# A change to a kernel

A Trainium2 kernel in raw Bass. Each change is traced through the code before it is run; then its result is given, and at the end why.

## The inputs

From the reference program:

~~~python
D_MODEL = 1024
BATCH = 1
SEQ = 512
DEPTH = 2
GROUP_WIDTH = 256
MIX_WIDTH = 4 * GROUP_WIDTH
Q_BLOCK = 128
EPS = 1e-6
D_FF = 2816
A_HEADS = 4
A_HEAD_DIM = 64
IDX_HEADS = 8
IDX_DIM = 32
TOPK_MAX = 256
REL_BUCKETS = 32
REL_MAX_DIST = 128
B_HEADS = 4
B_KEY_DIM = 32
B_VAL_DIM = 64
B_GATE_RANK = 16
B_GATE_TAU = 16.0
B_CHUNK = 64
C_CHANNELS = 256
C_KERNEL = 31
D_HEADS = 4
D_Q_RANK = 256
D_KV_RANK = 128
D_NOPE = 64
D_ROPE = 32
D_V = 64
D_QK = D_NOPE + D_ROPE
ROPE_THETA = 10000.0
IN_WIDTHS = (
    A_HEADS * A_HEAD_DIM, A_HEADS * A_HEAD_DIM, A_HEADS * A_HEAD_DIM,
    IDX_HEADS * IDX_DIM, IDX_DIM, IDX_HEADS,
    B_HEADS * B_KEY_DIM, B_HEADS * B_KEY_DIM, B_HEADS * B_VAL_DIM,
    B_GATE_RANK, B_HEADS * B_VAL_DIM,
    2 * C_CHANNELS,
    D_Q_RANK, D_KV_RANK, D_ROPE,
)
IN_WIDTH = sum(IN_WIDTHS)
N_EVEN = (DEPTH + 1) // 2
N_ODD = DEPTH // 2
HEAD_DIM = 64
ATT_HEADS = D_MODEL // (2 * HEAD_DIM)
ATT_WIDTH = ATT_HEADS * HEAD_DIM
ATT_BLOCK = 128
def setup_inputs(seed=0):
    out = dict(first_inputs(seed))
    for name, value in second_inputs(seed + 1).items():
        if name != "x":
            out[name + "_2"] = value
    return out
def setup_inputs(seed=0):
    import zlib
    import numpy as np
    out = dict(_drawn_inputs(seed))
    spreads = {}
    factors = {'a_q_norm': 6.361,
     'a_k_norm': 6.045,
     'd_qa_norm': 6.422,
     'd_kva_norm': 2.993,
     'd_q_norm': 6.984,
     'd_k_norm': 7.126,
     's5_a_re_2': 200.0,
     'rg_conv_b_2': 4.158,
     'rg_b_r_2': 64.0,
     'rg_b_i_2': 42.476,
     's5_a_im_2': 56.68,
     's5_log_dt_2': 60.368,
     's5_b_re_2': 64.0,
     's5_b_im_2': 64.0,
     's5_c_re_2': 64.0,
     's5_c_im_2': 64.0}
    for name, (base, spread) in spreads.items():
        noise = np.random.default_rng([zlib.crc32(name.encode()), seed]).standard_normal(out[name].shape)
        drawn = base * np.exp(spread * noise) if base else spread * noise
        out[name] = __import__('jax').numpy.asarray(drawn.astype(out[name].dtype))
    for name, factor in factors.items():
        out[name] = (out[name] * factor).astype(out[name].dtype)
    return out
~~~

## The kernel

This version passes the check below. Parts that the changes do not touch are left out, as marked.

~~~python
import math
from itertools import count
import numpy as np
import concourse.bass as bass
from concourse import mybir
from contextlib import ExitStack
F32 = mybir.dt.float32
F32R = mybir.dt.float32r
I32 = mybir.dt.int32
ALU = mybir.AluOpType
ACT = mybir.ActivationFunctionType
AX = mybir.AxisListType
P = 128
SEQ = 512
TB = SEQ // P
D = 1024
KD = D // P
FF = 2816
NF = FF // P
DEPTH = 2
# ... lines 21 to 23 left out
TOPK = min(256, SEQ // 4)
A_HEADS, A_DIM = 4, 64
IDX_HEADS, IDX_DIM = 8, 32
B_HEADS, B_KEY, B_VAL, B_CHUNK, B_RANK = 4, 32, 64, 64, 16
NCH = SEQ // B_CHUNK
# ... lines 29 to 31 left out
E_HEADS, E_DIM, E_ROPE = 8, 64, 16
# ... lines 33 to 35 left out
S5_Q = 4
GQ = SSM_G // S5_Q
LRU_TAPS = 4
# ... lines 39 to 125 left out
ROWS2 = [("rg_conv_b_2", 8), ("rg_b_r_2", 8), ("rg_b_i_2", 8), ("rg_lam_2", 8),
         ("rg_conv_w_2", 8 * LRU_TAPS)]
# ... lines 128 to 134 left out
RL, NRL = row_starts(LAYER_ROWS)
R2, NR2 = row_starts([("layers", DEPTH * NRL)] + ROWS2)
NR3 = DEPTH * TAPS * 2
Z_LABELS = ["cg0", "ca0", "cg1", "ca1", "br0", "br1", "iq0", "iq1", "ik", "misc", "aq0", "aq1", "ak0", "ak1", "dcq0", "dcq1",
            "dckv", "bq", "bk"]
# ... lines 140 to 145 left out
IDX_UNITS = [(tb, h) for tb in (3, 2, 1) for h in range(IDX_HEADS)]
Z_IDX = [0] * 10 + [3] * 6 + [2] * 3
# ... lines 148 to 154 stand in the diff
assert len(Z_TAPS) == len(Z_ROUNDS) == NZU and sum(Z_TAPS) == 2 * TAPS
Z_SEQ = []
_left = list(IDX_UNITS)
# ... lines 158 to 188 left out
class Stage:
# ... lines 190 to 192 left out
    def after(self):
        n = len(self.loads)
        return (self.units + n, self.splits + 1, self.results + self.result, self.ffns + self.is_ffn,
                [self.slots[q] + sum(l for m, l in enumerate(self.loads) if self.slot(m) == q) for q in range(SLOTS)])
    def slot(self, n):
        return (self.units + n) % SLOTS
    def loaded(self, n):
        q = self.slot(n)
        return 16 * (self.slots[q] + sum(l for m, l in enumerate(self.loads[:n + 1]) if self.slot(m) == q))
    def last_in(self, slots):
        return self.units + max(n for n in range(len(self.loads)) if self.slot(n) in slots) + 1
STAGES, _before = {}, (0, 0, 0, 0, [0] * SLOTS)
for _n in [(_k, _l) for _l in range(DEPTH) for _k in ("ffn1", "in", "out", "ffn2")] + [
        ("out", "even"), ("ffn", "even"), ("in", "odd"), ("out", "odd"), ("ffn", "odd")]:
    _ffn = _n[0].startswith("ffn")
    _loads = Z_LOADS if _n[0] == "in" and _n[1] != "odd" else [1] * (UNITS if _ffn else 2 * KD if _n[0] == "in" else KD)
    STAGES[_n] = Stage(_before, _loads, _n[0] != "in", _ffn)
# ... lines 210 to 217 left out
def pairs_to(t, j):
    return sum(4 if u in LATE_TURNS else 3 for u in range(t)) + j
def last_pairs_to(t):
    return sum(u not in LATE_TURNS for u in range(t)) + 1
# ... lines 222 to 224 left out
MEAN_M = DOWN_BANKS.index(MEAN_BANK)
FIN_BANKS = (0, 2, 5, 4)
# ... lines 227 to 233 stand in the diff
class Sem:
    def __init__(self, h, per, start):
        self.h, self.per, self.start = h, per, start
    def by(self, layer, k):
        return self.start + layer * self.per + k
# ... lines 239 to 241 left out
def program(nc, I, out):
    ctx = ExitStack()
    with ctx:
# ... lines 245 to 261 left out
        col2 = sb("col2", [P, NR2])
# ... lines 263 to 271 left out
        arena = sb("arena", [P, 46, SEQ])
# ... lines 273 to 285 left out
        pb = [ctx.enter_context(nc.psum_tensor(f"bank{i}", [P, SEQ], F32)) for i in range(8)]
        bias_dram = nc.dram_tensor("bias_by_distance", [A_HEADS, BIAS_N], F32, kind="Internal")
        def C(name):
            a, w = CONST_COLS[name]
            if a >= CONST_W - PRO_W:
                a -= CONST_W - PRO_W
                return arena[:, 12:14, :].rearrange("p t c -> p (t c)")[:, a:a + w]
            return cst[:, a:a + w]
        def T(n):
            return arena[:, n, :]
# ... lines 296 to 311 left out
        t_ab, t_qe, t_kdt, t_um = 23, 44, 42, 9
        t_o, t_osq, t_or = [10, 20], [39, 41], [2, 36]
# ... lines 314 to 321 left out
        def Sst(c):
            return scratch[:, (c - 1) // 2, ((c - 1) % 2) * 256:((c - 1) % 2) * 256 + 256]
# ... lines 324 to 329 left out
        b_values = arena[:, t_bv:t_bv + 2, :].rearrange("p t c -> p (t c)").rearrange("p (b c) -> p b c", b=TB)
# ... lines 331 to 336 left out
        e_q, e_k, e_v, e_u, e_cos, e_sin = 0, 4, 8, 12, 16, 17
# ... lines 338 to 352 left out
        rope_t = [T(32), T(33)]
# ... lines 354 to 361 left out
        spc = sb("spc", [P, 8, KD])
# ... lines 363 to 367 left out
        xpad = arena[:, 0:9, :].rearrange("p t c -> p (t c)")[:, 0:KD * (LRU_TAPS - 1 + SEQ)].rearrange(
# ... lines 369 to 411 left out
        top_max = sem("top_max", 3 * TOPK // 8)
        top_rep = sem("top_rep", 3 * TOPK // 8)
# ... lines 414 to 424 left out
        y_conv = sem("y_conv", 2)
# ... lines 426 to 434 left out
        u_msk = sem("u_msk", NCH - 1)
        s_ready = sem("s_ready", NCH - 1)
        at_ps = sem("at_ps", TB)
        at_sb = sem("at_sb", 2 * TB)
        o_ps = sem("o_ps", 2)
        o_sq = sem("o_sq", 2)
        on_ps = sem("on_ps", 2)
        on_ln = sem("on_ln", 2)
        on_r = sem("on_r", 2)
        o_n = sem("o_n", 2)
        y_b = sem("y_b", 2)
# ... lines 446 to 473 left out
        par = sem("par")
        par_act = sem("par_act")
        cd_ps = sem("cd_ps")
        cd_sb = sem("cd_sb")
        x_pow = sem("x_pow", 12)
# ... lines 479 to 499 left out
        rot_ps = sem("rot_ps")
        rot_s = sem("rot_s")
        rot_c = sem("rot_c")
        rot_ready = sem("rot_ready")
# ... lines 504 to 508 left out
        pad_zero = sem("pad_zero")
# ... lines 510 to 513 left out
        sp_step = sem("sp_step")
# ... lines 515 to 801 left out
        def pe_z(pe, st):
            ni = 0
            for n, t in enumerate(Z_SEQ):
# ... lines 805 to 843 left out
                else:
                    pe.e.wait_ge(mn_ln.h, mn_ln.by(pe.l, 6))
                    for q in range(Z_TOK):
# ... lines 847 to 850 left out
                        for r in range(2):
                            k = 2 * q + r
                            for tb in range(TB):
                                cols = slice(tb * P, (tb + 1) * P)
# ... lines 855 to 871 left out
                nc.tensor.matmul(bank, C("blk64"), T(t_zsq[i]), start=True, stop=True).then_inc(mn_ps.h, 1)
# ... lines 873 to 906 left out
        def pe_mixers(pe):
# ... lines 908 to 910 left out
            for i in range(8 + 1):
# ... lines 912 to 930 left out
                if i == 1:
# ... lines 932 to 935 left out
                    for tb in range(TB):
# ... lines 937 to 950 left out
                if i == 6:
                    pe.e.wait_ge(dr_s.h, dr_s.by(pe.l, 5))
                    pe.e.wait_ge(conv_sq.h, conv_sq.by(pe.l, 2))
# ... lines 954 to 978 stand in the diff
                if i < U:
                    ops["ready"](pe, i)
# ... lines 981 to 1012 left out
                if u >= 0 and u % 8 == 7:
# ... lines 1014 to 1017 left out
                    for tb in range(TB):
# ... lines 1019 to 1030 left out
            return T(t_bm[BM.index(u) % 3])[:, 0:(tb + 1) * P], 0
        def hyb_v(m, h, b):
            t = t_dv if m == "D" else t_av
# ... lines 1034 to 1045 stand in the diff
                eng.e.wait_ge(dh_ready.h, dh_ready.by(eng.l, h + 1))
                eng.e.wait_ge(dn_x.h, dn_x.by(eng.l, 5 + h))
            if m == "A" and h == 0 and tb == 0:
                eng.e.wait_ge(mn_x.h, mn_x.by(eng.l, 4))
                eng.e.wait_ge(pro_sb.h, 4 + 2 + A_HEADS)
            if u in BM:
                eng.e.wait_ge(att_bm.h, att_bm.by(eng.l, BM.index(u) + 1))
# ... lines 1053 to 1058 left out
        E_UNITS = [("E", h, tb) for h in range(E_HEADS) for tb in range(TB)]
        e_vv = arena[:, e_v:e_v + 4, :]
        def even_qk(m, h):
            r = 64 * (h % 2)
            return T(e_q + h // 2)[r:r + 64, :], T(e_k + h // 2)[r:r + 64, :]
        def even_ready(eng, u):
            if u == 0:
                eng.e.wait_ge(glu_sb.h, 4)
            m, h, tb = E_UNITS[u]
            if tb == 0 and h % 2 == 0:
                eng.e.wait_ge(rot_ready.h, 2 * (h // 2) + 2)
            if u == 0:
                eng.e.wait_ge(ez_sb.h, len(E_Z))
        EVEN = dict(qk=even_qk, mask=lambda m, h, tb, u: (C("lnmult")[:, SEQ - (tb + 1) * P:], 0),
                    v=lambda m, h, b: e_vv[:, b, h * E_DIM:(h + 1) * E_DIM], ready=even_ready)
        def pe_even(pe, norms):
            inc = [0, 0]
            nz = 0
            for t in E_SEQ:
# ... lines 1078 to 1123 left out
                elif t[0] == "v":
# ... lines 1125 to 1130 left out
                    for g in range(GQ):
                        cols = slice(g * S5_N, (g + 1) * S5_N)
# ... lines 1133 to 1217 left out
        def _(e):
# ... lines 1219 to 1260 left out
            pe_out(pe, STAGES["out", "even"], Y_EVEN, att_free)
# ... lines 1262 to 1265 left out
            pe_out(pe, STAGES["out", "odd"], Y_ODD, lambda pe, m: None)
            pe_mean(pe, post_turn(2), 2)
            pe_ffn(pe, STAGES["ffn", "odd"], n + 3)
            pe_mean(pe, post_turn(3), 3)
            for n in range(2 * TB):
                q, tb = n // TB, n % TB
# ... lines 1272 to 1278 left out
        def act_squares(act, n):
            nc.scalar.preload_act_table_set(LN_EXP)
            for k in range(KD):
                act.e.wait_ge(x_ready.h, n * KD + (k + 1))
                nc.scalar.activation(T(SQ + k), x[:, k, :], ACT.Square).then_inc(sq_done.h, 1)
        def act_norm(act, n, st=None):
            act_squares(act, n)
            act.e.wait_ge(norm_ps.h, turn(n) + 1)
            nc.scalar.activation(T(RT), pb[MEAN_BANK][:, :], ACT.Ln, bias=C("eps")).then_inc(norm_ln.h, 1)
# ... lines 1288 to 1295 stand in the diff
            if n == 0:
                act_units(act, st, 0, 2)
            else:
                for j, k in enumerate(order):
# ... lines 1300 to 1302 left out
                    nc.scalar.activation(xn_hi[:, k, :], x[:, k, :], ACT.Identity, scale=g(k)).then_inc(xn_hi_ready.h, 1)
                    nc.scalar.activation(T(SQ + j), x[:, k, :], ACT.Square).then_inc(sq_done.h, 1)
# ... lines 1305 to 1309 left out
            nc.scalar.activation(gain_r, gain_r, ACT.Exp, scale=-0.5).then_inc(norm_r.h, 1)
            if n == 0:
                for k in range(KD):
                    nc.scalar.activation(xn_hi[:, k, :], x[:, k, :], ACT.Identity, scale=g(k)).then_inc(xn_hi_ready.h, 1)
                for h in range(A_HEADS):
                    act.e.wait_ge(pro_ps.h, KD + 4 + 2 + h + 1)
                    nc.scalar.activation(bias[:, h, :], pb[4 + h][:, :], ACT.Copy).then_inc(pro_sb.h, 1)
                act_units(act, st, 2, 4)
            nc.scalar.preload_act_table(ACT.Silu if st.is_ffn else ACT.Gelu_apprx_tanh)
        def chunk_hi(st, k):
            return (z_hi if st in Z_STAGES else xn_hi)[:, k, :]
        def split_unit(slot):
            nc.scalar.activation(w_hi[:, slot, :, :].rearrange("p k c -> p (k c)"), wunit[:, slot, :], ACT.Copy).then_inc(u_hi.h, 1)
# ... lines 1323 to 1346 left out
        def rstd(act, src, dst, ln, r, k):
            nc.scalar.activation(dst, src, ACT.Ln, bias=C("eps")[0:dst.shape[0], :]).then_inc(ln.h, 1)
            act.e.wait_ge(ln.h, ln.by(act.l, k))
            nc.scalar.activation(dst, dst, ACT.Exp, scale=-0.5).then_inc(r.h, 1)
# ... lines 1351 to 1362 left out
        def act_z(act, st):
# ... lines 1364 to 1367 left out
            for n, t in enumerate(Z_SEQ):
# ... lines 1369 to 1377 left out
                elif t[0] == "iw":
                    act.e.wait_ge(z_ps.h, z_ps.by(act.l, 1))
                    nc.scalar.activation(wA, bank[:, 0:32], ACT.Copy,
                                         scale=float((IDX_DIM * IDX_HEADS) ** -0.5)).then_inc(z_sb.h, 1)
                elif t[0] == "z":
# ... lines 1383 to 1392 left out
                    else:
                        f = {"br": ACT.Silu, "cg": ACT.Sigmoid}.get(label[:2], ACT.Copy)
                        scale = float(B_KEY ** -0.5) if label == "bq" else 1.0
# ... lines 1396 to 1427 left out
        def act_mixers(act):
            for i in range(8 + 1):
                if i < 8:
# ... lines 1431 to 1434 left out
                    if i in (4, 5):
                        nc.scalar.activation(T(t_hsq[i % 2])[64:96, :], T(t_kpe)[64:96, :], ACT.Square)
                    nc.scalar.activation(T(t_hsq[i % 2])[0:w, :], pb[i % 2][0:w, :], ACT.Square).then_inc(dh_sq.h, 1)
                    nc.scalar.activation(T(t_hraw[i % 2])[0:w, :], pb[i % 2][0:w, :], ACT.Copy).then_inc(dh_sq.h, 1)
                if i >= 1:
# ... lines 1440 to 1445 left out
                    rstd(act, pb[2][0:D_QK, :], T(t_hr[u % 2])[0:D_QK, :], dn_ln, dn_r, u + 1)
                if i == 1:
                    act.e.wait_ge(kt_ps.h, kt_ps.by(act.l, 1))
                    nc.scalar.activation(T(t_kdt), pb[7][:, :], ACT.Copy).then_inc(kt_sb.h, 1)
                if i == 2:
                    for q in range(2):
                        act.e.wait_ge(dv_ps.h, dv_ps.by(act.l, q + 1))
                        act.e.wait_ge(g_exp.h, g_exp.by(act.l, 4))
                        nc.scalar.activation(T(t_dv + q), pb[4 + q][:, :], ACT.Copy).then_inc(dv_sb.h, 1)
                if i == 4:
                    for ct in range(2):
                        act.e.wait_ge(conv.h, conv.by(act.l, TAPS * (ct + 1)))
                        nc.scalar.activation(T(t_csq[ct]), T(t_hc[ct]), ACT.Square).then_inc(conv_sq.h, 1)
                if i == 7:
                    act.e.wait_ge(mn_ps.h, mn_ps.by(act.l, 7))
                    rstd(act, pb[3][:, :], T(t_cr), mn_ln, mn_r, 7)
            act.e.wait_ge(mn_x.h, mn_x.by(act.l, 11))
            for ct in range(2):
                nc.scalar.activation(y[:, 4 + ct, :], T(t_hc[ct]), ACT.Silu).then_inc(y_conv.h, 1)
# ... lines 1465 to 1476 stand in the diff
                if first:
                    first(act, i)
                if i < U:
# ... lines 1480 to 1484 left out
                    nc.scalar.activation(p_buf(units, i)[:, 0:N], pb[(0, 1, 4)[i % 3]][:, 0:N], ACT.Exp,
                                         bias=nmax[:, c:c + 1], accum_out=psum_[:, c:c + 1]).then_inc(att_exp.h, 1)
                u = i - 4
                if 0 <= u < U:
# ... lines 1489 to 1495 left out
                    nc.scalar.activation(o_buf(units, p)[:, a:a + 64], pb[6 + u % 2][:, a:a + 64], ACT.Identity,
                                         scale=rsum[:, u % 4:u % 4 + 1]).then_inc(att_on.h, 1)
                u = i - 6
                if u >= 0 and u % 8 == 7:
                    act.e.wait_ge(att_y.h, att_y.by(act.l, u // 8 + 1))
                    o = pb[5][:, :]
                    nc.scalar.activation(xn_hi[:, ytile(u // 8), :], o, ACT.Copy).then_inc(xn_hi_ready.h, 1)
                    nc.scalar.activation(y[:, ytile(u // 8), :], o, ACT.Copy).then_inc(y_att.h, 1)
                if 6 <= i < 10:
                    mixed(act, i - 6)
                    k = order[i - 6]
                    nc.scalar.activation(xn_hi[:, k, :], y[:, k, :], ACT.Copy).then_inc(xn_hi_ready.h, 1)
# ... lines 1508 to 1512 left out
        def act_units(act, st, a, b):
            for n in range(a, b):
                act.e.wait_ge(u_in[st.slot(n)].h, st.loaded(n))
# ... lines 1516 to 1530 stand in the diff
            act.e.wait_ge(par.h, 3)
            nc.scalar.activation(pow_e, pow_e, ACT.Exp).then_inc(par_act.h, 1)
            act.e.wait_ge(par.h, 9)
            nc.scalar.activation(c_sin, c_fr, ACT.Sin, scale=TWO_PI).then_inc(par_act.h, 1)
            nc.scalar.activation(c_cos, c_f2, ACT.Sin, scale=TWO_PI).then_inc(par_act.h, 1)
            act.e.wait_ge(par.h, 15)
            nc.scalar.activation(pow_s, pow_s, ACT.Sin, scale=TWO_PI).then_inc(par_act.h, 1)
            nc.scalar.activation(pow_c, pow_c, ACT.Sin, scale=TWO_PI).then_inc(par_act.h, 1)
# ... lines 1539 to 1541 left out
            for t in E_SEQ:
                if t[0] == "z":
# ... lines 1544 to 1552 left out
                    if n == "v":
                        act.e.wait_ge(q_pow.h, 3 * S5_Q)
                        nc.scalar.activation(e_vv[:, 2 * c:2 * c + 2, (b % 2) * 256:(b % 2 + 1) * 256],
                                             bank[:, :].rearrange("p (q c) -> p q c", q=2), ACT.Copy).then_inc(ez_sb.h, 1)
                    else:
                        dst = T(dict(u=e_u, q=e_q, k=e_k)[n] + i)
# ... lines 1559 to 1562 left out
                        nc.scalar.activation(dst, src, ACT.Copy,
                                             scale=float(E_DIM ** -0.5) if n == "q" else 1.0).then_inc(ez_sb.h, 1)
# ... lines 1565 to 1603 left out
        def act_post(act, m, st):
            nc.scalar.preload_act_table_set(LN_EXP)
            for k in range(KD):
# ... lines 1607 to 1610 left out
                nc.scalar.activation(T(SQ + k), down_bank(k), ACT.Square).then_inc(sq_done.h, 1)
# ... lines 1612 to 1614 left out
            nc.scalar.activation(T(RT2), T(RT2), ACT.Exp, scale=-0.5).then_inc(norm_r.h, 1)
        def act_gates(act, b):
            for g in range(2):
                for m in (2 * b, 2 * b + 1):
                    act.e.wait_ge(og_ps.h, 4 * b + 2 * g + m % 2 + 1)
                    bcol = R2["rg_b_i_2" if g else "rg_b_r_2"] + m
                    nc.scalar.activation(T((o_i if g else o_r) + m), pb[4 + 2 * g + m % 2][:, :], ACT.Sigmoid,
                                         bias=col2[:, bcol:bcol + 1]).then_inc(og_sb.h, 1)
        def act_decay(act, half):
            act.e.wait_ge(og_sb.h, 2 * KD // 2 * (half + 1))
            act.e.wait_ge(sp_step.h, SP_STEPS)
            ks = range(LRU_HALF * half, LRU_HALF * (half + 1))
            for k in ks:
                if half:
                    act.e.wait_ge(o_b.h, k - LRU_HALF + 1)
                nc.scalar.activation(o_fac[k % LRU_HALF], T(o_r + k), ACT.Tanh, scale=spc[:, 7, k:k + 1]).then_inc(o_th.h, 1)
            for k in ks:
                act.e.wait_ge(o_th.h, k + 1)
                nc.scalar.activation(T(o_r + k), T(o_r + k), ACT.Exp, scale=spc[:, 7, k:k + 1]).then_inc(o_a.h, 1)
        def act_sqrt(act, half):
            for k in range(LRU_HALF * half, LRU_HALF * (half + 1)):
# ... lines 1636 to 1643 stand in the diff
                act_units(act, st, n + 4, min(n + 5, 2 * KD))
                if n in GATES_AT:
# ... lines 1646 to 1654 left out
            for k in range(KD):
# ... lines 1656 to 1658 left out
                nc.scalar.activation(xn_hi[:, k, :], T(o_xc + k), ACT.Copy).then_inc(xn_hi_ready.h, 1)
                act_units(act, then, k + 2, min(k + 3, SLOTS))
            act_units(act, then, SLOTS, KD)
            act_units(act, STAGES["ffn", "odd"], 0, 2)
# ... lines 1663 to 1801 left out
        def dve_units(dve, st, a, b):
            for n in range(a, b):
                dve.e.wait_ge(u_hi.h, st.units + n + 1)
                split_rest(st.slot(n))
# ... lines 1806 to 1827 left out
        TOP_N = TOPK // 8
        def dve_top(dve, first, end):
            for nt in range(first, min(end, 3 * TOP_N)):
                tb, r = 3 - nt // TOP_N, nt % TOP_N
                if r:
                    dve.e.wait_ge(top_rep.h, top_rep.by(dve.l, nt))
                else:
                    dve.e.wait_ge(idx_mask.h, idx_mask.by(dve.l, 4 - tb))
                nc.vector.max(m8, score(tb)).then_inc(top_max.h, 1)
                dve.e.wait_ge(top_max.h, top_max.by(dve.l, nt + 1))
                nc.vector.match_replace(score(tb), m8, score(tb), SENTINEL).then_inc(top_rep.h, 1)
                if r == TOP_N - 1:
                    dve.e.wait_ge(top_rep.h, top_rep.by(dve.l, nt + 1))
                    nc.vector.tensor_scalar(score(tb), score(tb), 0.9 * SENTINEL, NEG, ALU.is_gt, ALU.mult).then_inc(top_done.h, 1)
# ... lines 1842 to 1856 left out
        def dve_z_gate(dve):
# ... lines 1858 to 1868 left out
            mid = b[:, :, B_CHUNK // 2 - 1:B_CHUNK // 2].to_broadcast([P, NCH, B_CHUNK])
            end = b[:, :, B_CHUNK - 1:B_CHUNK].to_broadcast([P, NCH, B_CHUNK])
# ... lines 1871 to 1886 left out
        def dve_z(dve, st):
            ni = nc_ = nt = 0
            for n in range(2, NZU):
                dve_units(dve, st, n, n + 1)
# ... lines 1891 to 1896 left out
                    dve_z_gate(dve)
                dve_z_norm(dve, Z_NORMED.get(n, ()))
# ... lines 1899 to 1905 stand in the diff
            nc.vector.tensor_tensor(um, pb[6 + c % 2][:, 0:256], C("headblk"), ALU.mult).then_inc(u_msk.h, 1)
            dve.e.wait_ge(u_msk.h, u_msk.by(dve.l, c + 1))
            if c == 0:
                dve.e.sem_inc(s_ready.h, 1)
            else:
                dve.e.wait_ge(s_ready.h, s_ready.by(dve.l, c))
                nc.vector.scalar_tensor_tensor(out=Sst(c + 1), in0=Sst(c), scalar=glast[:, c:c + 1], in1=um,
                                               op0=ALU.mult, op1=ALU.add).then_inc(s_ready.h, 1)
        def dve_inside(dve, tb):
            dve.e.wait_ge(at_ps.h, at_ps.by(dve.l, tb + 1))
            for q in range(2):
# ... lines 1917 to 1919 left out
                nc.vector.tensor_tensor(att_diag[r, tb, :, r], src, tri, ALU.mult).then_inc(at_sb.h, 1)
        def dve_mixers(dve):
            for n, (e_, t) in enumerate(((T(t_qe), t_bq), (W(w_e1), t_bq), (W(w_e2), t_bk))):
# ... lines 1923 to 1930 left out
            for i in range(8 + 1):
# ... lines 1932 to 1960 left out
                if 1 <= i < NCH:
# ... lines 1962 to 1964 left out
                if i == 7:
                    dve.e.wait_ge(mn_r.h, mn_r.by(dve.l, 7))
                    for ct in range(2):
# ... lines 1968 to 1979 stand in the diff
                                               in1=T(t_or[pr]), op0=ALU.mult, op1=ALU.mult).then_inc(o_n.h, 1)
        def dve_attention(dve, units, st, order, then, first=None):
            U = len(units)
            for i in range(U + 2):
# ... lines 1984 to 2007 left out
                if 15 <= i < 15 + SLOTS:
                    dve_units(dve, st, i - 15, i - 14)
# ... lines 2010 to 2041 left out
        def dve_even(dve):
            V = nc.vector
            ts, tt, stt = V.tensor_scalar, V.tensor_tensor, V.scalar_tensor_tensor
# ... lines 2045 to 2047 left out
                return c.unsqueeze(1).to_broadcast([P, 2 * S5_L, SSM_G])
            def wide(c):
                return c.unsqueeze(2).to_broadcast([P, SSM_G, SSM_C])
# ... lines 2051 to 2056 stand in the diff
            done(2)
            tt(pw, powers, steps(c_ard), ALU.mult).then_inc(par.h, 1)
            ts(c_t1, c_th, float(1 / (2 * math.pi)), None, ALU.mult).then_inc(par.h, 1)
            done(4)
            ts(c_n, c_t1, MAGIC, None, ALU.add).then_inc(par.h, 1)
            done(5)
            ts(c_n, c_n, MAGIC, None, ALU.subtract).then_inc(par.h, 1)
# ... lines 2064 to 2066 left out
            ts(c_t2, c_fr, 0.25, None, ALU.is_gt).then_inc(par.h, 1)
            done(8)
            stt(c_f2, c_fr, 0.25, c_t2, ALU.add, ALU.subtract).then_inc(par.h, 1)
            tt(pa, powers, steps(c_fr), ALU.mult).then_inc(par.h, 1)
            done(10)
            ts(pow_c, pow_a, MAGIC, None, ALU.add).then_inc(par.h, 1)
            done(11)
            ts(pow_c, pow_c, MAGIC, None, ALU.subtract).then_inc(par.h, 1)
            done(12)
            tt(pow_s, pow_a, pow_c, ALU.subtract).then_inc(par.h, 1)
            done(13)
# ... lines 2078 to 2084 stand in the diff
            tt(c_nim, c_r, c_sin, ALU.mult).then_inc(par.h, 1)
            tt(c_den, c_are, c_are, ALU.mult).then_inc(par.h, 1)
            tt(c_t1, c_aim, c_aim, ALU.mult).then_inc(par.h, 1)
# ... lines 2088 to 2090 left out
            V.reciprocal(c_den, c_den).then_inc(par.h, 1)
# ... lines 2092 to 2103 left out
            ts(c_sfre, c_fre, C("sgn")[:, 0:1], None, ALU.mult).then_inc(par.h, 1)
            done(30)
            ts(c_sfim, c_fim, C("sgn")[:, 0:1], None, ALU.mult).then_inc(par.h, 1)
# ... lines 2107 to 2111 left out
            tt(b2, bb, wide(c_sfre), ALU.mult).then_inc(par.h, 1)
            tt(t2, ba, wide(c_fim), ALU.mult).then_inc(par.h, 1)
            done(34)
# ... lines 2115 to 2121 stand in the diff
            for i in range(S5_Q):
                gs = slice(GQ * i, GQ * (i + 1))
# ... lines 2124 to 2126 left out
                tt(xq, ar, v1, ALU.mult).then_inc(x_pow.h, 1)
                if i:
                    dve.e.wait_ge(x_pow.h, 3 * i)
                tt(s5_xt, ai, v2, ALU.mult).then_inc(x_pow.h, 1)
                dve.e.wait_ge(x_pow.h, 3 * i + 2)
                tt(xq, xq, s5_xt, ALU.add).then_inc(x_pow.h, 1)
            ts(c_t1, c_fr, float(S5_L), None, ALU.mult).then_inc(par.h, 1)
            done(41)
            ts(c_n, c_t1, MAGIC, None, ALU.add).then_inc(par.h, 1)
            done(42)
            ts(c_n, c_n, MAGIC, None, ALU.subtract).then_inc(par.h, 1)
# ... lines 2138 to 2145 left out
            ts(s5_cos, s5_sin, MAGIC, None, ALU.add).then_inc(par.h, 1)
            done(46)
            ts(s5_cos, s5_cos, MAGIC, None, ALU.subtract).then_inc(par.h, 1)
# ... lines 2149 to 2151 left out
            ts(s5_cos, s5_sin, 0.25, None, ALU.is_gt).then_inc(par.h, 1)
# ... lines 2153 to 2162 left out
            for q in range(2):
                red = (T(45), W(10))[q]
                if q == 0:
                    V.tensor_copy(ang, T(e_pos).bitcast(I32)).then_inc(tab.h, 1)
                    dve.e.wait_ge(tab.h, next(tab_n))
                    ts(ang, ang, C("freq"), None, ALU.mult).then_inc(tab.h, 1)
                    dve.e.wait_ge(tab.h, next(tab_n))
                    ts(rnd, ang, float(1 / (2 * math.pi)), MAGIC, ALU.mult, ALU.add).then_inc(tab.h, 1)
                    dve.e.wait_ge(tab.h, next(tab_n))
                else:
                    ts(rnd, ang, float(1 / (2 * math.pi)), 0.25, ALU.mult, ALU.add).then_inc(tab.h, 1)
                    dve.e.wait_ge(tab.h, next(tab_n))
                    ts(rnd, rnd, MAGIC, None, ALU.add).then_inc(tab.h, 1)
                    dve.e.wait_ge(tab.h, next(tab_n))
                ts(rnd, rnd, MAGIC, None, ALU.subtract).then_inc(tab.h, 1)
                dve.e.wait_ge(tab.h, next(tab_n))
                stt(red, rnd, -C1, ang, ALU.mult, ALU.add).then_inc(tab.h, 1)
                dve.e.wait_ge(tab.h, next(tab_n))
                stt(red, rnd, -C2, red, ALU.mult, ALU.add).then_inc(tab.h, 1)
                dve.e.wait_ge(tab.h, next(tab_n))
                stt(red, rnd, -C3, red, ALU.mult, ALU.add).then_inc(tab.h, 1)
                dve.e.wait_ge(tab.h, next(tab_n))
                if q:
                    ts(red, red, float(np.float32(math.pi / 2)), None, ALU.add).then_inc(tab.h, 1)
                    dve.e.wait_ge(tab.h, next(tab_n))
                lim = float(np.nextafter(np.float32(math.pi), np.float32(0)))
                ts(red, red, lim, -lim, ALU.min, ALU.max).then_inc(tab.h, 1)
                dve.e.wait_ge(tab.h, next(tab_n))
# ... lines 2191 to 2194 left out
            def rotated(i):
                a0, (a1, a2) = s5_h[i], s5_a[i % 2]
# ... lines 2197 to 2203 stand in the diff
                    dve.e.wait_ge(q_pow.h, 3 * S5_Q)
                tt(a0, pb[2 + i % 2][:, :], s5_cos[:, i, :], ALU.mult).then_inc(s5_rot.h, 1)
# ... lines 2206 to 2212 left out
                for g in range(GQ):
                    cols = slice(g * S5_N, (g + 1) * S5_N)
                    r = c_r8[:, GQ * i + g:GQ * i + g + 1].to_broadcast([P, S5_N])
                    ins = V.tensor_tensor_scan(a1[:, cols], r, a0[:, cols], 0.0, ALU.mult, ALU.add)
# ... lines 2217 to 2219 left out
                tt(a2, a1, s5_sin[:, i, :], ALU.mult).then_inc(s5_g.h, 1)
            for i in range(S5_Q):
# ... lines 2222 to 2252 stand in the diff
            dve.e.wait_ge(sp_step.h, next(sp_n))
            tt(S[3], S[1], S[3], ALU.mult).then_inc(sp_step.h, 1)
            dve.e.wait_ge(sp_step.h, next(sp_n))
            tt(S[4], S[3], S[3], ALU.mult).then_inc(sp_step.h, 1)
            dve.e.wait_ge(sp_step.h, next(sp_n))
            ts(S[5], S[4], 1 / 19, None, ALU.mult).then_inc(sp_step.h, 1)
            dve.e.wait_ge(sp_step.h, next(sp_n))
            for o in (17, 15, 13, 11, 9, 7, 5, 3):
                stt(S[5], S[5], 1 / o, S[4], ALU.add, ALU.mult).then_inc(sp_step.h, 1)
                dve.e.wait_ge(sp_step.h, next(sp_n))
            stt(S[5], S[5], 1.0, S[3], ALU.add, ALU.mult).then_inc(sp_step.h, 1)
            dve.e.wait_ge(sp_step.h, next(sp_n))
            ts(S[2], S[2], 0.0, None, ALU.max).then_inc(sp_step.h, 1)
            dve.e.wait_ge(sp_step.h, next(sp_n))
            stt(S[6], S[5], 2.0, S[2], ALU.mult, ALU.add).then_inc(sp_step.h, 1)
            dve.e.wait_ge(sp_step.h, next(sp_n))
# ... lines 2269 to 2274 stand in the diff
                    dve.e.wait_ge(cv.h, LRU_TAPS * (k + 1))
                    tt(xpad[:, k, 0:SEQ], T(o_r + k), T(o_r + k), ALU.mult).then_inc(o_a2.h, 1)
                for k in range(LRU_HALF * half, LRU_HALF * (half + 1)):
                    dve.e.wait_ge(o_a2.h, k + 1)
                    fac = o_fac[k % LRU_HALF]
                    stt(fac, xpad[:, k, 0:SEQ], 1.0, fac, ALU.add, ALU.mult).then_inc(o_q.h, 1)
            def scans(half):
# ... lines 2282 to 2284 left out
                for k in range(LRU_HALF * half, LRU_HALF * (half + 1)):
# ... lines 2286 to 2289 left out
                    V.tensor_tensor_scan(T(o_xc + k), T(o_r + k), T(o_i + k), 0.0, ALU.mult, ALU.add).then_inc(o_h.h, 1)
            st = STAGES["in", "odd"]
            dve.e.wait_ge(norm_r.h, turn(3 * DEPTH + 2) + 1)
            for n in range(2 * KD):
                k = n
                dve.e.wait_ge(unit_ps.h, st.units + n + 1)
                dst = xpad[:, n, LRU_TAPS - 1:] if n < KD else T(o_gel + n - KD)
# ... lines 2297 to 2408 left out
        def pool_mixers(pool):
# ... lines 2410 to 2421 left out
            for pr in range(2):
                pool.e.wait_ge(o_n.h, o_n.by(pool.l, pr + 1))
                nc.gpsimd.tensor_tensor(y[:, 2 + pr, :], T(t_o[pr]), T(t_br[pr]), ALU.mult).then_inc(y_b.h, 1)
# ... lines 2425 to 2434 left out
        def pool_even(pool):
            G = nc.gpsimd
# ... lines 2437 to 2443 stand in the diff
                qm = s5_qm[:, gs, :].rearrange("p g (t c) -> p g t c", c=SSM_C)
                d1, d2 = [T(t).rearrange("p (g c) -> p g c", c=SSM_C)[:, gs, :].unsqueeze(2).to_broadcast([P, GQ, S5_L, SSM_C])
# ... lines 2446 to 2452 left out
            for i in range(8):
                t = T((e_q if i % 2 == 0 else e_k) + i // 2)
                pool.e.wait_ge(rot_ps.h, i + 1)
                tt(t, t, T(e_cos), ALU.mult).then_inc(rot_c.h, 1)
# ... lines 2457 to 2460 left out
        def pool_odd(pool):
            st = STAGES["in", "odd"]
# ... lines 2463 to 2506 left out
    I = {n[3:]: nc.dram_tensor(n, a.shape, mybir.dt.from_np(a.dtype), kind="ExternalInput").ap()
         for n, a in arrays.items()}
# ... lines 2509 to 2512 left out
~~~

## The check

Each version is built for the chip and then run in the instruction-level simulator with its race detector on. The run must end, and the outputs must be finite and agree with the reference within bounds. A version can fail by a data race, a semaphore race, a deadlock, NaN or inf, wrong values, a read of memory that it has not written, or a refusal by the build. The simulator fills memory that was never written with NaN and refuses most reads of bytes that still belong to an earlier tile. The race detector takes semaphore waits and drains, with what follows from them, as order. Queue order serves between TensorE's matmuls and transposes, except in the row-tile case below; on another engine it does not order a compute instruction's write after an earlier compute instruction's read, whatever the distance. It also counts as data races, when nothing orders them, two engines on one PSUM bank and 32-partition quadrant, reads included; two matmuls from different row tiles of one tiling mode into one bank and quadrant; and two Pool instructions in which different Q7 cores both read or both write the same 16 partitions, the cores being counted from each operand's start partition. A wait on an engine's compute instruction covers its earlier compute instructions. Most reads of SBUF or PSUM bytes last written under another tensor's name are refused, padding included.

## Change 1, to the kernel above

~~~diff
--- before.py
+++ after.py
@@ -148,7 +148,7 @@
 Z_TAPS = [0] * 4 + [6] * 8 + [4] * 2 + [3] * 2 + [0] * 7
 Z_ROUNDS = [0] * 14 + [1] * 2 + [3, 2, 2, 2, 2, 3, 5]
 Z_MEANS = {"dcq0": (0, 1), "dcq1": (2, 3), "dckv": (4,), "bq": (5,)}
-Z_RSTD = {"dcq1": (0,), "dckv": (1,), "bq": (2, 3), "bk": (4, 5)}
+Z_RSTD = {"dcq1": (0, 1), "dckv": (2, 3), "bq": (4, 5)}
 Z_NORMED = {18: (0,), 19: (1,), 20: (2, 3), 21: (4, 5), 22: (6,)}
 MEAN_BANKS = (5, 6, 7, 4, 5, 6)
 assert len(Z_IDX) == len(Z_LABELS) and sum(Z_IDX) == len(IDX_UNITS)
@@ -227,7 +227,7 @@
 IN_BANKS = (0, 2, 1, 3)
 Z_STAGES = [STAGES["in", _l] for _l in range(DEPTH)]
 E_HALF = [(STAGES["out", "even"].slot(0) // 2 + _b) % 2 for _b in range(len(E_BLOCKS) + 2)]
-Y_HYB, Y_EVEN, Y_ODD = [2, 3, 4, 5, 6, 7, 0, 1], [4, 5, 6, 7, 0, 1, 2, 3], list(range(KD))
+Y_HYB, Y_EVEN, Y_ODD = [4, 5, 2, 3, 6, 7, 0, 1], [4, 5, 6, 7, 0, 1, 2, 3], list(range(KD))
 X1 = (1 + 3 * DEPTH) * KD
 IDX_POS = [n for n, t in enumerate(Z_SEQ) if t[0] == "idx"]
 N_ROW_DMAS = len(ROWS1) + DEPTH * (len(LAYER_ROWS) + 3) + len(ROWS2) + 1 + 4
@@ -954,25 +954,25 @@
                     nc.tensor.matmul(pb[3][:, :], C("mean256"), T(t_csq[0]), start=True, stop=False)
                     nc.tensor.matmul(pb[3][:, :], C("mean256"), T(t_csq[1]), start=False, stop=True).then_inc(mn_ps.h, 1)
             pe.e.wait_ge(dh_sq.h, dh_sq.by(pe.l, 16))
+            pe.e.wait_ge(at_sb.h, at_sb.by(pe.l, 2 * TB))
             for pr in range(2):
                 for tb in range(TB):
-                    pe.e.wait_ge(at_sb.h, at_sb.by(pe.l, 2 * (tb + 1)))
                     for q in range(2):
                         h = 2 * pr + q
-                        nc.tensor.matmul(pb[pr][64 * q:64 * q + 64, tb * P:(tb + 1) * P], b_values[:, tb, h * B_VAL:(h + 1) * B_VAL],
+                        nc.tensor.matmul(pb[4 + pr][64 * q:64 * q + 64, tb * P:(tb + 1) * P], b_values[:, tb, h * B_VAL:(h + 1) * B_VAL],
                                          att_diag[:, tb, h, :], start=(tb == 0), stop=False, skip_group_check=True)
             for pr in range(2):
                 for c in range(1, NCH):
                     cols = slice(c * B_CHUNK, (c + 1) * B_CHUNK)
                     pe.e.wait_ge(s_ready.h, s_ready.by(pe.l, c))
-                    mm = nc.tensor.matmul(pb[pr][:, cols], Sst(c)[:, pr * P:(pr + 1) * P], T(t_qe)[:, cols],
+                    mm = nc.tensor.matmul(pb[4 + pr][:, cols], Sst(c)[:, pr * P:(pr + 1) * P], T(t_qe)[:, cols],
                                           start=False, stop=True, skip_group_check=True)
                 mm.then_inc(o_ps.h, 1)
-            pe_out_mean(pe, 0)
         def pe_out_mean(pe, pr):
-            pe.e.wait_ge(o_sq.h, o_sq.by(pe.l, pr + 1))
-            pe.e.wait_ge(u_msk.h, u_msk.by(pe.l, NCH - 1))
-            nc.tensor.matmul(pb[6 + pr][:, :], C("blk64"), T(t_osq[pr]), start=True, stop=True).then_inc(on_ps.h, 1)
+            pe.e.wait_ge(o_sq.h, o_sq.by(pe.l, 2))
+            if pr:
+                pe.e.wait_ge(on_ln.h, on_ln.by(pe.l, 1))
+            nc.tensor.matmul(pb[5][:, :], C("blk64"), T(t_osq[pr]), start=True, stop=True).then_inc(on_ps.h, 1)
         def pe_attention(pe, units, ops):
             U = len(units)
             for i in range(U + 6):
@@ -1034,12 +1034,13 @@
             v = arena[:, t:t + 2, :].rearrange("p t c -> p (t c)").rearrange("p (b c) -> p b c", b=TB)
             return v[:, b, h * 64:(h + 1) * 64]
         def hyb_ready(eng, u):
-            if u == 1:
-                pe_out_mean(eng, 1)
+            if u in (3, 5):
+                pe_out_mean(eng, (u - 3) // 2)
             if u == 2:
+                eng.e.wait_ge(o_sq.h, o_sq.by(eng.l, 1))
                 eng.e.wait_ge(dn_ln.h, dn_ln.by(eng.l, 8))
                 eng.e.wait_ge(mn_ln.h, mn_ln.by(eng.l, 7))
-            if u == 3:
+            if u == 8:
                 eng.e.wait_ge(on_ln.h, on_ln.by(eng.l, 2))
             m, h, tb = HYB_UNITS[u]
             if m == "D" and tb == 0:
@@ -1288,8 +1289,9 @@
             act.e.wait_ge(norm_ln.h, turn(n) + 1)
             nc.scalar.activation(T(RT), T(RT), ACT.Exp, scale=-0.5).then_inc(norm_r.h, 1)
             if st:
-                nc.scalar.preload_act_table(ACT.Sigmoid)
                 for k in range(KD):
+                    if k == KD - 1:
+                        nc.scalar.preload_act_table(ACT.Sigmoid)
                     act.e.wait_ge(xn_ready.h, XN_READY[n] + k + 1)
                     nc.scalar.activation(chunk_hi(st, k), xn[:, k, :], ACT.Copy).then_inc(xn_hi_ready.h, 1)
         def act_late_norm(act, n, st, g, order=tuple(range(KD))):
@@ -1465,12 +1467,13 @@
             nc.scalar.preload_act_table_set(LN_EXP)
             for pr in range(2):
                 act.e.wait_ge(o_ps.h, o_ps.by(act.l, pr + 1))
-                nc.scalar.activation(T(t_osq[pr]), pb[pr][:, :], ACT.Square)
-                nc.scalar.activation(T(t_o[pr]), pb[pr][:, :], ACT.Copy).then_inc(o_sq.h, 1)
+                nc.scalar.activation(T(t_osq[pr]), pb[4 + pr][:, :], ACT.Square)
+                nc.scalar.activation(T(t_o[pr]), pb[4 + pr][:, :], ACT.Copy).then_inc(o_sq.h, 1)
         def hyb_out_factor(act, i):
-            if i in (1, 2):
-                act.e.wait_ge(on_ps.h, on_ps.by(act.l, i))
-                rstd(act, pb[6 + i - 1][:, :], T(t_or[i - 1]), on_ln, on_r, i)
+            if i in (4, 6):
+                pr = (i - 4) // 2
+                act.e.wait_ge(on_ps.h, on_ps.by(act.l, pr + 1))
+                rstd(act, pb[5][:, :], T(t_or[pr]), on_ln, on_r, pr + 1)
         def act_attention(act, units, ytile, st, order, mixed, then, first=None):
             U = len(units)
             for i in range(U + 6):
@@ -1516,15 +1519,17 @@
                 split_unit(st.slot(n))
         def hyb_mixed(act, n):
             if n < 2:
-                act.e.wait_ge(y_b.h, y_b.by(act.l, n + 1))
+                act.e.wait_ge(y_conv.h, y_conv.by(act.l, n + 1))
             else:
-                act.e.wait_ge(y_conv.h, y_conv.by(act.l, n - 1))
+                act.e.wait_ge(y_b.h, y_b.by(act.l, n - 1))
         def even_mixed(act, n):
             act.e.wait_ge(y_ssm.h, n + 1)
         TWO_PI = 6.283185
         def act_even(act):
             act.e.wait_ge(pro_sb.h, 2 + 4)
             nc.scalar.activation(c_dt, c_ldt, ACT.Exp).then_inc(par_act.h, 1)
+            act.e.wait_ge(sp_step.h, 2)
+            nc.scalar.activation(spc[:, 1, :], spc[:, 0, :], ACT.Exp, scale=-1.0).then_inc(par_act.h, 1)
             act.e.wait_ge(par.h, 2)
             nc.scalar.activation(c_r, c_ard, ACT.Exp).then_inc(par_act.h, 1)
             nc.scalar.activation(c_r8, c_ard, ACT.Exp, scale=float(S5_L)).then_inc(par_act.h, 1)
@@ -1636,8 +1641,6 @@
                 act.e.wait_ge(o_q.h, k + 1)
                 nc.scalar.activation(o_fac[k % LRU_HALF], o_fac[k % LRU_HALF], ACT.Sqrt, scale=-1.0).then_inc(o_sqrt.h, 1)
         def act_odd(act):
-            act.e.wait_ge(sp_step.h, 2)
-            nc.scalar.activation(spc[:, 1, :], spc[:, 0, :], ACT.Exp, scale=-1.0).then_inc(par_act.h, 1)
             act.e.wait_ge(pad_zero.h, 1)
             st, then = STAGES["in", "odd"], STAGES["out", "odd"]
             for n in range(2 * KD):
@@ -1899,7 +1902,9 @@
                 dve_top(dve, nt, nt + Z_ROUNDS[n])
                 nt += Z_ROUNDS[n]
         HEAD_TOP = sum(Z_ROUNDS)
-        HEAD_PART = 2
+        HEAD_ROUNDS = [2, 2, 1, 1, 1, 1, 1, 1, 1]
+        HEAD_END = HEAD_TOP + sum(HEAD_ROUNDS)
+        END_ROUNDS = 4
         def dve_chunk(dve, c):
             dve.e.wait_ge(u_ps.h, u_ps.by(dve.l, c + 1))
             um = Sst(1) if c == 0 else T(t_um)[:, (c % 2) * 256:(c % 2) * 256 + 256]
@@ -1968,12 +1973,15 @@
                         col = RL["c_norm"] + ct
                         nc.vector.scalar_tensor_tensor(out=T(t_hc[ct]), in0=T(t_hc[ct]), scalar=cur[:, col:col + 1], in1=T(t_cr),
                                                        op0=ALU.mult, op1=ALU.mult).then_inc(mn_x.h, 1)
-                top = HEAD_TOP + i * HEAD_PART
-                dve_top(dve, top, top + HEAD_PART)
-            dve_top(dve, top + HEAD_PART, 3 * TOP_N)
+                top = HEAD_TOP + sum(HEAD_ROUNDS[:i])
+                dve_top(dve, top, top + HEAD_ROUNDS[i])
+            dve_top(dve, HEAD_END, HEAD_END + END_ROUNDS)
         def hyb_out_norm(dve, i):
-            if i in (2, 3):
-                pr = i - 2
+            if i >= 2:
+                top = HEAD_END + END_ROUNDS + i - 2
+                dve_top(dve, top, top + 1)
+            if i in (5, 7):
+                pr = (i - 5) // 2
                 col = RL["b_out_norm"]
                 dve.e.wait_ge(on_r.h, on_r.by(dve.l, pr + 1))
                 nc.vector.scalar_tensor_tensor(out=T(t_o[pr]), in0=T(t_o[pr]), scalar=cur[:, col:col + 1],
@@ -2051,6 +2059,13 @@
             powers = C("powers").unsqueeze(2).to_broadcast([P, 2 * S5_L, SSM_G])
             pa, ps, pc, pw = [t.rearrange("p (i g) -> p i g", g=SSM_G) for t in (pow_a, pow_s, pow_c, pow_e)]
             dve.e.wait_ge(pro_sb.h, 2 + 4)
+            sp_n = count(1)
+            lam = col2[:, R2["rg_lam_2"]:R2["rg_lam_2"] + KD]
+            S = [spc[:, i, :] for i in range(8)]
+            ts(S[2], lam, -1.0, None, ALU.mult).then_inc(sp_step.h, 1)
+            dve.e.wait_ge(sp_step.h, next(sp_n))
+            tt(S[0], lam, S[2], ALU.max).then_inc(sp_step.h, 1)
+            dve.e.wait_ge(sp_step.h, next(sp_n))
             dve.e.wait_ge(par_act.h, 1)
             tt(c_th, c_aim, c_dt, ALU.mult).then_inc(par.h, 1)
             tt(c_ard, c_are, c_dt, ALU.mult).then_inc(par.h, 1)
@@ -2078,7 +2093,7 @@
             ts(pow_c, pow_s, 0.25, None, ALU.is_gt).then_inc(par.h, 1)
             done(14)
             stt(pow_c, pow_s, 0.25, pow_c, ALU.add, ALU.subtract).then_inc(par.h, 1)
-            dve.e.wait_ge(par_act.h, 6)
+            dve.e.wait_ge(par_act.h, 7)
             tt(c_nre, c_r, c_cos, ALU.mult).then_inc(par.h, 1)
             done(16)
             ts(c_nre, c_nre, 1.0, None, ALU.subtract).then_inc(par.h, 1)
@@ -2115,7 +2130,7 @@
             tt(b1, b1, t1, ALU.add).then_inc(par.h, 1)
             done(36)
             tt(b2, b2, t2, ALU.subtract).then_inc(par.h, 1)
-            dve.e.wait_ge(par_act.h, 8)
+            dve.e.wait_ge(par_act.h, 9)
             tt(T(e_ar), pow_e, pow_c, ALU.mult).then_inc(par.h, 1)
             tt(T(e_ai), pow_e, pow_s, ALU.mult).then_inc(par.h, 1)
             done(40)
@@ -2197,7 +2212,7 @@
                 dve.e.wait_ge(v_ps.h, i + 1)
                 if i == 0:
                     dve.e.wait_ge(tab_sin.h, 2)
-                    dve.e.wait_ge(par_act.h, 3)
+                    dve.e.wait_ge(par_act.h, 4)
                 if i == 1:
                     dve.e.wait_ge(tab_sin.h, 4)
                 if i == 2:
@@ -2222,31 +2237,7 @@
                 rotated(i)
             state(S5_Q - 1)
             dve.e.wait_ge(q_pow.h, 3 * S5_Q)
-            for i in range(8 + 1):
-                if i < 8:
-                    dve.e.wait_ge(rot_ps.h, i + 1)
-                    if i >= 2:
-                        dve.e.wait_ge(rot_ready.h, i - 1)
-                    tt(rope_t[i % 2], pb[2 + 2 * (i % 2)][:, :], T(e_sin), ALU.mult).then_inc(rot_s.h, 1)
-                if i >= 1:
-                    u = i - 1
-                    t = T((e_q if u % 2 == 0 else e_k) + u // 2)
-                    dve.e.wait_ge(rot_s.h, u + 1)
-                    dve.e.wait_ge(rot_c.h, u + 1)
-                    tt(t, t, rope_t[u % 2], ALU.add).then_inc(rot_ready.h, 1)
-        def dve_odd(dve):
-            V = nc.vector
-            ts, tt, stt = V.tensor_scalar, V.tensor_tensor, V.scalar_tensor_tensor
-            dve_units(dve, STAGES["in", "odd"], 2, 4)
-            V.memset(xpad[:, :, 0:LRU_TAPS - 1], 0.0).then_inc(pad_zero.h, 1)
-            sp_n = count(1)
-            lam = col2[:, R2["rg_lam_2"]:R2["rg_lam_2"] + KD]
-            S = [spc[:, i, :] for i in range(8)]
-            ts(S[2], lam, -1.0, None, ALU.mult).then_inc(sp_step.h, 1)
-            dve.e.wait_ge(sp_step.h, next(sp_n))
-            tt(S[0], lam, S[2], ALU.max).then_inc(sp_step.h, 1)
-            dve.e.wait_ge(sp_step.h, next(sp_n))
-            dve.e.wait_ge(par_act.h, 9)
+            dve.e.wait_ge(par_act.h, 2)
             ts(S[3], S[1], 2.0, None, ALU.add).then_inc(sp_step.h, 1)
             dve.e.wait_ge(sp_step.h, next(sp_n))
             V.reciprocal(S[3], S[3]).then_inc(sp_step.h, 1)
@@ -2269,6 +2260,23 @@
             ts(S[7], S[6], -8.0, None, ALU.mult).then_inc(sp_step.h, 1)
             dve.e.wait_ge(sp_step.h, next(sp_n))
             assert next(sp_n) == SP_STEPS + 1
+            for i in range(8 + 1):
+                if i < 8:
+                    dve.e.wait_ge(rot_ps.h, i + 1)
+                    if i >= 2:
+                        dve.e.wait_ge(rot_ready.h, i - 1)
+                    tt(rope_t[i % 2], pb[2 + 2 * (i % 2)][:, :], T(e_sin), ALU.mult).then_inc(rot_s.h, 1)
+                if i >= 1:
+                    u = i - 1
+                    t = T((e_q if u % 2 == 0 else e_k) + u // 2)
+                    dve.e.wait_ge(rot_s.h, u + 1)
+                    dve.e.wait_ge(rot_c.h, u + 1)
+                    tt(t, t, rope_t[u % 2], ALU.add).then_inc(rot_ready.h, 1)
+        def dve_odd(dve):
+            V = nc.vector
+            ts, tt, stt = V.tensor_scalar, V.tensor_tensor, V.scalar_tensor_tensor
+            dve_units(dve, STAGES["in", "odd"], 2, 4)
+            V.memset(xpad[:, :, 0:LRU_TAPS - 1], 0.0).then_inc(pad_zero.h, 1)
             def squares(half):
                 for k in range(LRU_HALF * half, LRU_HALF * (half + 1)):
                     dve.e.wait_ge(o_a.h, k + 1)
@@ -2437,7 +2445,7 @@
             tt = G.tensor_tensor
             pool.e.wait_ge(norm_ps.h, 3 * DEPTH + 1)
             G.memset(s5_tm, 0.0).then_inc(t_zero.h, 1)
-            pool.e.wait_ge(par.h, 40)
+            pool.e.wait_ge(x_pow.h, 3 * S5_Q)
             pool.e.wait_ge(cd_sb.h, 2)
             for i in range(S5_Q):
                 gs = slice(GQ * i, GQ * (i + 1))
~~~

### Trace

1. The diff in order.
- `Z_RSTD`: rstd pairs (0,1), (2,3), (4,5) move to labels dcq1, dckv, bq; semaphores mn_ps, mn_ln, mn_r.
- `Y_HYB`: y tiles 4, 5 now precede 2, 3.
- pe_mixers: B output moves from banks 0, 1 to banks 4, 5; one at_sb wait; the closing mean is dropped.
- pe_out_mean: both means go to bank 5; the u_msk wait is removed.
- hyb_ready: means at u = 3 and 5, o_sq wait at u = 2, on_ln wait moved to u = 8.
- act_norm: Sigmoid preload delayed to the last chunk.
- ACT squares and copies read banks 4, 5; hyb_out_factor runs at i = 4, 6.
- hyb_mixed: conv first, then B.
- act_even gains the spc Exp; act_odd loses it.
- DVE top-k: HEAD_ROUNDS, END_ROUNDS, then one round per attention trip; hyb_out_norm at i = 5, 7.
- dve_even gains the softplus chain; par_act waits become 7, 9, 4, with a new 2.
- Pool waits x_pow 12 in place of par 40.

2. Z_RSTD. Means come at dcq0 (0,1), dcq1 (2,3), dckv (4), bq (5). ACT now needs mn_ps 2 at dcq1, 4 at dckv and 6 at bq. The first two lag PE by one label; the third meets mean 5 in the same label. Does mean 5 need ACT work later than that rstd? By MEAN_BANKS (5,6,7,4,5,6), mean 5 reuses bank 6 from mean 1, whose Ln now happens at dcq1, earlier than the old dckv. Mean 4 reuses bank 5 from mean 0, read at dcq1 as before. The lines placing the mean in pe_z and the rstd in act_z are left out; the visible numbers show no cycle. `mn_ln.by(pe.l, 6)` is reached earlier than it was.

3. B output in banks 4, 5. Who read them last? `pb[4 + q]` for dv is copied by ACT at i = 2; PE waits dh_sq 16, incremented by ACT at i = 7 (two increments per trip, 8 trips), and this covers the earlier copies. DVE's reads for att_diag carry at_sb; the new wait for all 2 * TB = 8 precedes the first matmul. Starts: tb == 0 clears a 64-partition pair of quadrants per q; tb = 1..3 find clear bits and overwrite; the chunk matmuls then add. This is the Trainium skill's PSUM rule of start only on the first matmul in a bank and quadrant. The q halves occupy disjoint quadrants.

4. The removed u_msk wait. Banks 6, 7 are read by `pb[6 + c % 2]` in dve_chunk, and PE writes bank 6 again for attention unit 0. Is that write still ordered? PE waits s_ready 1..7 in the chunk loop. s_ready 7 is incremented at c = 6, after DVE waited u_msk 7. All seven reads are covered. Bank 7's kt copy by ACT at i = 1 is covered by dh_sq 16.

5. Attention score banks are (0, 1, 4). Trips 0 and 1 write banks 0, 1, last read under dh_sq 16. Trip 2 writes bank 4, read by ACT's Square and Copy for pr = 0; `o_sq.by(eng.l, 1)` at u == 2 sits on the Copy, and the Square precedes it on ACT. Closed.

6. Bank 5. At u = 3 PE waits o_sq 2, so ACT has read the pr = 1 output, then writes mean 0. At u = 5 it waits on_ln 1, the Ln that read mean 0, then writes mean 1. The attention output reaches bank 5 at i = 12 (u = i − 5 = 7), after on_ln 2 at u = 8. No two engines meet there.

7. Deadlock among those. ACT i = 4 waits on_ps 1, from PE trip 3. PE trip 5 waits on_ln 1, from the start of ACT trip 4. ACT i = 6 waits on_ps 2, from PE trip 5; PE trip 8 waits on_ln 2. ACT trips 4 and 5 handle u = i − 4 = 0 and 1, far short of PE trip 8. DVE i = 5 needs on_r 1 (start of ACT trip 4) and i = 7 needs on_r 2 (start of ACT trip 6); ACT trip 5 needs DVE results up to trip 5. Each wait points backwards. The Ln and Exp keep the LN_EXP set that attention's Exp also uses.

8. Mixed order. Trips 6, 7 take n = 0, 1 → y_conv 1, 2, tiles 4, 5; trips 8, 9 take y_b 1, 2, tiles 2, 3, from Pool after DVE trips 5 and 7. These match the new Y_HYB. The call passing `order` and the weight order are left out, as are arena users of tiles 39, 41, 2, 36, 10, 20 in early attention; the longer lives of t_osq and t_or cannot be checked further on printed lines.

9. Top-k count. sum(Z_ROUNDS) = 2 + 3 + 8 + 3 + 5 = 21. HEAD_ROUNDS sums to 11, so HEAD_END = 32; plus 4 gives 36. hyb_out_norm at i = 2..13 supplies 36..47, and 3 * TOP_N = 48. No round is missed or repeated. m8: the next max follows a top_rep wait in every case, including tb changes at 16 and 32, where the previous round waited before its tensor_scalar. Would attention need the last mask before trip 13? The y tiles go 6, 7 (D) before 0, 1 (A), with eight units per tile, so A begins at unit 16. HYB_UNITS itself is left out, but this order puts the masks after trip 13.

10. Softplus move. DVE does sp_step 1, 2 before anything depending on par_act; ACT increments par_act 1 for c_dt, waits sp_step 2, then writes spc[1] as par_act 2. The list becomes c_r 3, c_r8 4, pow_e 5, c_sin 6, c_cos 7, pow_s 8, pow_c 9. DVE waits 7 before c_cos and c_sin, 9 before pow_c, 4 before c_r8, and 2 before S[1]: all correct. S[0] and S[2] are written by DVE under col2, already behind pro_sb 6. act_decay still waits SP_STEPS, and the step order is unchanged.

11. Pool's wait. x_pow 12 ends a DVE loop that follows par 40, so it covers the old wait and orders the x_pow temporaries too. Pool's memset precedes the wait, so t_zero stays available; no printed DVE line before x_pow waits on Pool.

12. The preload at k = KD − 1 leaves Copy running under LN_EXP. The Trainium skill's ScalarE page says copy is filler in every set. Harmless.

13. Weighing: no fault is established on printed lines. The riskiest access is the bank 5 reuse between mean 0, its Ln and mean 1, closed by `pe.e.wait_ge(on_ln.h, on_ln.by(pe.l, 1))`; next is attention's write of bank 6 without u_msk, closed by s_ready 7. The residue is a tile-lifetime race in arena tiles whose other users are left out. The forecast is a pass.

Verdict before the run: it passes the check (chance of passing: 77 in 100).

### Result

The version passed the check. It also gave the right result on a Trainium2 chip.

## Why change 1 passed

A near version failed with a data race:

~~~text
RaceCondition: Single-core race (core 0)
READ(arena) without proper synchronization with prior op WRITE(arena) which is DVE instruction #425, but this READ is only synchronized with DVE instructions through #424.
Prior Instruction I-12828 : DVE MatchReplace wait:S[top_max]>=36 out=[dt.float32@arena_set+17792:[[23552, 128], [1, 256]]] in=[dt.float32@small_set+32:[[64, 128], [1, 8]], dt.float32@arena_set+17792:[[23552, 128], [1, 256]]] imm_value=-3e+38  update:S[top_rep]++1
Current Instruction I-12832 : DVE Max wait:S[top_rep]>=34 out=[dt.float32@small_set+32:[[64, 128], [1, 8]]] in=[dt.float32@arena_set+17792:[[23552, 128], [1, 256]]]  update:S[top_max]++1
~~~

From that version to this one:

~~~diff
--- before.py
+++ after.py
@@ -1978,6 +1978,7 @@
             dve_top(dve, HEAD_END, HEAD_END + END_ROUNDS)
         def hyb_out_norm(dve, i):
-            top = HEAD_END + END_ROUNDS + i - 2
-            dve_top(dve, top, top + 1)
+            if i >= 2:
+                top = HEAD_END + END_ROUNDS + i - 2
+                dve_top(dve, top, top + 1)
             if i in (5, 7):
                 pr = (i - 5) // 2
~~~

The easiest break was the top-k handover. The Head ends with `dve_top(dve, HEAD_END, HEAD_END + END_ROUNDS)`, which is 32 to 36, after 21 + 11 = 32 rounds. Attention then supplies `top = HEAD_END + END_ROUNDS + i - 2`. With `if i >= 2:` trips 2 to 13 give rounds 36 to 47, so all 48 run once. Every Max with `r` nonzero waits `top_rep.by(dve.l, nt)`, the count left by the preceding round. At 16 and 32 the preceding round has itself waited.

Without the guard, trip 0 gives 36 + 0 - 2 = 34. That repeats round 34 after round 35 has been issued. The message shows this pair: a MatchReplace with `S[top_max]>=36` (round 35) writes the scores, and a Max with `S[top_rep]>=34` reads them. The wait for 34 covers only rounds through 33; by the message the read is synchronized with DVE instructions only through #424, and the write is #425. Rounds 34 and 35 would also remove extra values; their effect on the output was not run.

The rule is that a Vector read of what an earlier Vector instruction wrote needs a wait that covers the write, or an explicit drain. The message enforces it, and the Trainium skill's VectorE page says the DRAIN after every op does not make a same-engine read-after-write safe.

The trace in hindsight. The forecast was right. Step 9 decided it: "hyb_out_norm at i = 2..13 supplies 36..47" recounts correctly from 21, 11 and 4, with 3 * 16 = 48 as the total. It used the guard's bound without quoting `if i >= 2:`, and step 13 ranked bank 5 higher. Steps 2 and 8 left placement and arena users to unprinted lines. Step 9 inferred the unit order from the y tiles, and step 10's claim that `pro_sb` covers col2 rests on unprinted loads. The pass settles these doubts for this build, including the longer life of `t_osq` and `t_or`.

To carry over. When a numbered chain of semaphore-ordered rounds is split across loops, compute the round number at each loop's first trips. A repeated number makes its wait too low to cover the latest write.
